# A change to a kernel

A Trainium2 kernel in Tile. Each change is traced through the code before it is run; then its result is given, and at the end why.

## The reference

~~~python
import jax, jax.numpy as jnp
from jax import lax
import numpy as np
D_MODEL = 1024
BATCH = 1
SEQ = 128
DEPTH = 2
DEC_BATCH = 1
DEC_SEQ = 512
PAST_LEN = 128
GRID_W = 64
N_MIXERS = 2
N_FOURIER_LAYERS = (DEPTH + 1) // 2
N_NA_LAYERS = DEPTH // 2
N_HEADS = 16
HEAD_DIM = D_MODEL // N_HEADS
N_FOURIER_GROUPS = 8
FOURIER_GROUP_DIM = D_MODEL // N_FOURIER_GROUPS
WIN_ROWS_MAX = 8
WIN_COLS = 16
D_FF = 2816
N_MOD = 9
RMS_EPS = 1e-6
kernel_name = "hybrid_fnet_natten_macaron_step"
def _rmsnorm(x, g):
    x32 = x.astype(jnp.float32)
    y = x32 * lax.rsqrt(jnp.mean(x32 * x32, axis=-1, keepdims=True) + RMS_EPS)
    return (y * g.astype(jnp.float32)).astype(x.dtype)
def _modulation(cond, w_mod, b_mod):
    m = jax.nn.silu(cond) @ w_mod + b_mod
    return m.reshape(cond.shape[0], N_MOD, D_MODEL)
def _modulated_prenorm(x, g, m, k):
    return _rmsnorm(x, g) * (1 + m[:, 3 * k + 1, None]) + m[:, 3 * k, None]
def _swiglu(h, w1, w2):
    gate, up = jnp.split(h @ w1, 2, axis=-1)
    return (jax.nn.silu(gate) * up) @ w2
def _half_ffn(x, m, k, g_pre, g_post, w1, w2):
    h = _modulated_prenorm(x, g_pre, m, k)
    return x + 0.5 * m[:, 3 * k + 2, None] * _rmsnorm(_swiglu(h, w1, w2), g_post)
def _fourier_mix(h, w_in, w_out):
    b, s, _ = h.shape
    u = (h @ w_in).reshape(b, s, N_FOURIER_GROUPS, FOURIER_GROUP_DIM)
    f = jnp.fft.fft2(u.astype(jnp.float32), axes=(1, 3), norm="ortho").real
    return f.astype(h.dtype).reshape(b, s, D_MODEL) @ w_out
def _split_heads(t):
    b, s, _ = t.shape
    return t.reshape(b, s, N_HEADS, HEAD_DIM).transpose(0, 2, 1, 3)
def _merge_heads(t):
    b, h, s, dh = t.shape
    return t.transpose(0, 2, 1, 3).reshape(b, s, h * dh)
def _qkv(h, w_qkv):
    q, k, v = jnp.split(h @ w_qkv, 3, axis=-1)
    return _split_heads(q) * (HEAD_DIM ** -0.5), _split_heads(k), _split_heads(v)
def _context_attention(q, k, v):
    s = jnp.einsum('bhqd,bhkd->bhqk', q, k).astype(jnp.float32)
    p = jax.nn.softmax(s, axis=-1).astype(v.dtype)
    return jnp.einsum('bhqk,bhkd->bhqd', p, v)
def _neighbourhood_attention(q, k, v, k_ctx, v_ctx, rpb, rows):
    b, h, s, dh = q.shape
    kh = min(WIN_ROWS_MAX, rows)
    qg = q.reshape(b, h, rows, GRID_W, dh)
    kg = k.reshape(b, h, rows, GRID_W, dh)
    vg = v.reshape(b, h, rows, GRID_W, dh)
    cols = jnp.arange(GRID_W)
    col_start = jnp.clip(cols - WIN_COLS // 2, 0, GRID_W - WIN_COLS)
    col_idx = col_start[:, None] + jnp.arange(WIN_COLS)[None, :]
    col_off = col_idx - cols[:, None] + (WIN_COLS - 1)
    n_loc = kh * WIN_COLS
    def row_block(r):
        rs = jnp.clip(r - kh // 2, 0, rows - kh)
        q_r = lax.dynamic_index_in_dim(qg, r, axis=2, keepdims=False)
        k_rows = lax.dynamic_slice_in_dim(kg, rs, kh, axis=2)
        v_rows = lax.dynamic_slice_in_dim(vg, rs, kh, axis=2)
        k_win = jnp.take(k_rows, col_idx, axis=3)
        v_win = jnp.take(v_rows, col_idx, axis=3)
        bias_rows = lax.dynamic_slice_in_dim(rpb, rs - r + (WIN_ROWS_MAX - 1), kh, axis=1)
        bias = jnp.take(bias_rows, col_off, axis=2).transpose(0, 2, 1, 3)
        s_loc = jnp.einsum('bhwd,bhiwjd->bhwij', q_r, k_win).astype(jnp.float32) + bias[None].astype(jnp.float32)
        s_ctx = jnp.einsum('bhwd,bhpd->bhwp', q_r, k_ctx).astype(jnp.float32)
        logits = jnp.concatenate([s_loc.reshape(b, h, GRID_W, n_loc), s_ctx], axis=-1)
        p = jax.nn.softmax(logits, axis=-1).astype(v.dtype)
        p_loc = p[..., :n_loc].reshape(b, h, GRID_W, kh, WIN_COLS)
        p_ctx = p[..., n_loc:]
        return (jnp.einsum('bhwij,bhiwjd->bhwd', p_loc, v_win)
                + jnp.einsum('bhwp,bhpd->bhwd', p_ctx, v_ctx))
    o = lax.map(row_block, jnp.arange(rows))
    return o.transpose(1, 0, 3, 2, 4).reshape(b, s, h * dh)
def setup_inputs(seed: int = 0) -> dict:
    key = jax.random.key(seed)
    ks = jax.random.split(key, 18)
    f32 = jnp.float32
    def nrm(k, shape, scale):
        return jax.random.normal(k, shape, f32) * scale
    return {
        "x_prompt": nrm(ks[0], (BATCH, SEQ, D_MODEL), 1.0),
        "x_sample": nrm(ks[1], (DEC_BATCH, DEC_SEQ, D_MODEL), 1.0),
        "cache_k": nrm(ks[2], (DEC_BATCH, N_NA_LAYERS, N_HEADS, PAST_LEN, HEAD_DIM), 1.0),
        "cache_v": nrm(ks[3], (DEC_BATCH, N_NA_LAYERS, N_HEADS, PAST_LEN, HEAD_DIM), 1.0),
        "c": nrm(ks[4], (DEC_BATCH, D_MODEL), 1.0),
        "c_ctx": nrm(ks[5], (D_MODEL,), 1.0),
        "w_mod": nrm(ks[6], (DEPTH, D_MODEL, N_MOD * D_MODEL), 0.5 * D_MODEL ** -0.5),
        "b_mod": nrm(ks[7], (DEPTH, N_MOD * D_MODEL), 0.01),
        "norm_pre": 1.0 + nrm(ks[8], (DEPTH, 3, D_MODEL), 0.02),
        "norm_post": 1.0 + nrm(ks[9], (DEPTH, 3, D_MODEL), 0.02),
        "ffn_w1": nrm(ks[10], (DEPTH, 2, D_MODEL, 2 * D_FF), D_MODEL ** -0.5),
        "ffn_w2": nrm(ks[11], (DEPTH, 2, D_FF, D_MODEL), D_FF ** -0.5),
        "four_w_in": nrm(ks[12], (N_FOURIER_LAYERS, D_MODEL, D_MODEL), D_MODEL ** -0.5),
        "four_w_out": nrm(ks[13], (N_FOURIER_LAYERS, D_MODEL, D_MODEL), D_MODEL ** -0.5),
        "na_w_qkv": nrm(ks[14], (N_NA_LAYERS, D_MODEL, 3 * D_MODEL), D_MODEL ** -0.5),
        "na_w_out": nrm(ks[15], (N_NA_LAYERS, D_MODEL, D_MODEL), D_MODEL ** -0.5),
        "na_rpb": nrm(ks[16], (N_NA_LAYERS, N_HEADS, 2 * WIN_ROWS_MAX - 1, 2 * WIN_COLS - 1), 0.02),
    }
def reference(x_prompt, x_sample, cache_k, cache_v, c, c_ctx, w_mod, b_mod, norm_pre, norm_post,
              ffn_w1, ffn_w2, four_w_in, four_w_out, na_w_qkv, na_w_out, na_rpb):
    rows = x_sample.shape[1] // GRID_W
    xp = x_prompt
    xs = x_sample
    new_k = []
    new_v = []
    for i in range(DEPTH):
        m_ctx = _modulation(c_ctx[None, :], w_mod[i], b_mod[i])
        m_lat = _modulation(c, w_mod[i], b_mod[i])
        xp = _half_ffn(xp, m_ctx, 0, norm_pre[i, 0], norm_post[i, 0], ffn_w1[i, 0], ffn_w2[i, 0])
        xs = _half_ffn(xs, m_lat, 0, norm_pre[i, 0], norm_post[i, 0], ffn_w1[i, 0], ffn_w2[i, 0])
        hp = _modulated_prenorm(xp, norm_pre[i, 1], m_ctx, 1)
        hs = _modulated_prenorm(xs, norm_pre[i, 1], m_lat, 1)
        j = i // N_MIXERS
        if i % N_MIXERS == 0:
            yp = _fourier_mix(hp, four_w_in[j], four_w_out[j])
            ys = _fourier_mix(hs, four_w_in[j], four_w_out[j])
        else:
            qp, kp, vp = _qkv(hp, na_w_qkv[j])
            new_k.append(kp)
            new_v.append(vp)
            yp = _merge_heads(_context_attention(qp, kp, vp)) @ na_w_out[j]
            qs, ks_, vs = _qkv(hs, na_w_qkv[j])
            ys = _neighbourhood_attention(qs, ks_, vs, cache_k[:, j], cache_v[:, j], na_rpb[j], rows) @ na_w_out[j]
        xp = xp + m_ctx[:, 5, None] * _rmsnorm(yp, norm_post[i, 1])
        xs = xs + m_lat[:, 5, None] * _rmsnorm(ys, norm_post[i, 1])
        xp = _half_ffn(xp, m_ctx, 2, norm_pre[i, 2], norm_post[i, 2], ffn_w1[i, 1], ffn_w2[i, 1])
        xs = _half_ffn(xs, m_lat, 2, norm_pre[i, 2], norm_post[i, 2], ffn_w1[i, 1], ffn_w2[i, 1])
    new_cache_k = jnp.stack(new_k, axis=1)
    new_cache_v = jnp.stack(new_v, axis=1)
    return (xp, xs, new_cache_k, new_cache_v)
_drawn_inputs = setup_inputs
def setup_inputs(seed=0):
    import zlib
    import numpy as np
    out = dict(_drawn_inputs(seed))
    spreads = {}
    factors = {'b_mod': 2.987, 'norm_post': 5.421, 'na_rpb': 8.0}
    for name, (base, spread) in spreads.items():
        noise = np.random.default_rng([zlib.crc32(name.encode()), seed]).standard_normal(out[name].shape)
        drawn = base * np.exp(spread * noise) if base else spread * noise
        out[name] = __import__('jax').numpy.asarray(drawn.astype(out[name].dtype))
    for name, factor in factors.items():
        out[name] = (out[name] * factor).astype(out[name].dtype)
    return out
~~~

## The kernel

This version passes the check below. Parts that the changes do not touch are left out, as marked.

~~~python
from contextlib import ExitStack
from functools import partial
import numpy as np
import concourse.bacc as bacc
import concourse.bass as bass
import concourse.tile as tile
from concourse import mybir
from concourse.bass_utils import run_bass_kernel_spmd
from concourse.masks import make_identity
F32 = mybir.dt.float32
F32R = mybir.dt.float32r
AF = mybir.ActivationFunctionType
ALU = mybir.AluOpType
PSUM = bass.MemoryType.PSUM
P = 128
D = 1024
NCH = D // P
LAT = 512
CTX = 128
TOK = LAT + CTX
HALF = TOK // 2
DEPTH = 2
DFF = 2816
NF = DFF // P
HEADS = 16
HD = 64
QUADS = 4
GRID_W = 64
ROWS = 8
WIN = 16
GROUP = 128
EPS = 1e-6
MASKED = -1e30
UNIT = 1024
NWU = 6
NRAW = 4
NBLK = 20
PE_MOD = 4
PE_AT = (0, 2, 3, 5)
SLICES = ((0, 4), (4, 8), (8, 12), (12, 16), (16, 22))
FAST = range(4, NF - 2)
BEHIND = (28, 20, 28, 28, 24, 0)
BANKS = {"main": 4, "score": 2, "turn": 1, "sum": 1}
TEMPS = {"square": (2, TOK), "total": (2, TOK), "rms": (2, 3 * P), "left": (4, 384), "right": (3, 384)}
SEGS = (
# ... lines 46 to 48 left out
SPAN = ((0, HALF), (HALF, TOK))
BOTH = ((0, 0), (1, 0), (0, 1), (1, 1))
BM = 896
KL = 640
QUERY_SEGS = (((0, HALF, 64),), ((HALF, 448, HALF + 64), (448, LAT, 0)))
KEY_SEGS = (((0, P, P), (P, HALF, 3 * P)), ((HALF, 384, HALF + 256), (384, LAT, 0)))
BLOCK_KEYS = (slice(0, 3), slice(3, 0, -1), slice(2, 5), slice(0, 5, 2))
BLOCK_BIAS = (slice(0, 5, 2), slice(3, 6), slice(4, 7), slice(3, 6))
TAKEN = (
    ((0, 448, 64, ((0, 3), (2, None))), (64, 0, 64, ((1, 0), (2, None)))),
    ((0, 64, P, ((0, 1), (1, None), (2, 0))),),
    ((0, 192, P, ((0, None), (1, 1), (2, 2))),),
    ((0, 320, P, ((0, 3), (1, None), (2, 2))),),
)
QKV_ORDER = [("q", 0), ("k", 0), ("q", 1), ("k", 1), ("v0", 1), ("v1", 1), ("v0", 0), ("v1", 0), ("v0", 1), ("v1", 1)]
for _c in range(2, NCH):
    QKV_ORDER += [("q", _c), ("k", _c)]
    if _c % 2 == 0 and _c > 2:
        QKV_ORDER += [("v0", _c // 2), ("v1", _c // 2)]
QKV = list(dict.fromkeys(QKV_ORDER))
def queries(pair, p0):
    return pair[0][:, p0 * LAT : (p0 + 1) * LAT]
class Hidden:
    def __init__(self, block, quads):
        self.new, self.quads, self.blocks = block, quads, {}
    def block(self, part, c, half):
        key = (part, c // 4, half) if self.quads else (part, c // 2)
        if key not in self.blocks:
            self.blocks[key] = self.new(F32R).rearrange("p (c t) -> p c t", c=4 if self.quads else 2)
        return self.blocks[key]
    def at(self, part, c, half, n=1):
        b = self.block(part, c, half)
        if self.quads:
            return b[:, c % 4 : c % 4 + n, :]
        lo, hi = SPAN[half]
        return b[:, c % 2 : c % 2 + n, lo:hi]
    def chunk(self, c, half):
        return self.at(0, c, half)[:, 0, :], self.at(1, c, half)[:, 0, :]
    def tokens(self, part, c, a, b):
        return self.block(part, c, 0)[:, c % 2, a:b]
class Kernel:
    def __init__(self, ctx, tc, io, subs=6):
        self.tc, self.nc, self.io, self.subs = tc, tc.nc, io, subs
        pool = lambda name, bufs, **k: ctx.enter_context(tc.tile_pool(name=name, bufs=bufs, **k))
# ... lines 93 to 106 left out
        self.now = 0.0
        self.side = [None, None]
        self.normed = [[True, True], [True, True]]
        self.woven = []
        self.latest = None
        self.xs = {}
        self.hs = {n: Hidden(self.ring, n % 3 != 1) for n in range(DEPTH * 3)}
        self.fast = {}
    def name(self, what):
        self.serial += 1
        return f"{what}_{self.serial}"
    def bank(self, kind="main"):
        return self.psum.tile([P, 512], F32, tag=kind, name=self.name(kind), bufs=BANKS[kind])
    def temp(self, kind):
        n, width = TEMPS[kind]
        return self.tmp.tile([P, width], F32, tag=kind, name=self.name(kind), bufs=n)
    def ring(self, dt):
        return self.blkp.tile([P, 2 * TOK], dt, tag="blk", name=self.name("ring"))
    def col(self, n):
        return self.small.tile([P, n], F32, tag=f"col{n}", name=self.name("col"))
    def raw_tile(self, src, width=UNIT):
        t = self.raw.tile([P, UNIT], F32, tag="raw", name=self.name("raw"))[:, :width]
        self.nc.sync.dma_start(out=t, in_=src)
        return t
    def unit(self, i, ahead=3):
        while self.sent <= min(i + ahead, len(self.units) - 1):
            self.split_done[self.sent] = self.send(*self.units[self.sent])
            self.sent += 1
        return self.split_done[i]
    def send(self, kind, src):
        nc, two, one = self.nc, slice(512, UNIT), slice(0, 512)
        at = slice(0, UNIT)
        if kind in ("plain", "block", "gate"):
            raw = self.raw_tile(src)
            self.fast["gate"] = raw
        elif kind == "sums":
            up, gate = self.raw_tile(src), self.fast["gate"]
            raw = self.raw.tile([P, UNIT], F32, tag="raw", name=self.name("sums"))
            nc.vector.tensor_tensor(raw[:, one], gate[:, one], up[:, one], op=ALU.add)
            nc.vector.tensor_tensor(up[:, one], up[:, one], up[:, two], op=ALU.add)
            nc.vector.tensor_tensor(raw[:, two], gate[:, one], up[:, one], op=ALU.add)
            self.fast["up"], self.fast["sums"] = up, raw
        elif kind == "up":
# ... lines 150 to 157 left out
        else:
            hi, lo = (self.wts.tile([P, UNIT], F32R, tag=tag, name=self.name(tag))[:, :n] for tag in ("hi", "lo"))
# ... lines 160 to 162 left out
        return hi, lo
    def behind(self, n=1):
        for _ in range(n):
            if self.background:
                self.background.pop(0)()
    def split(self, hi, lo, src):
        self.nc.scalar.activation(hi, src, AF.Copy)
        return self.nc.vector.tensor_tensor(lo, src, hi.bitcast(F32), op=ALU.subtract)
    def mm3(self, out, whi, wlo, xhi, xlo, start, stop, more=False):
        mm = partial(self.nc.tensor.matmul, skip_group_check=True) if more else self.nc.tensor.matmul
        mm(out, whi, xhi, start=start, stop=False)
        mm(out, whi, xlo, start=False, stop=False)
        self.latest = mm(out, wlo, xhi, start=False, stop=stop)
        self.tick(3 * 0.46 * max(256, out.free_size()))
    def tick(self, ns):
        self.now += ns
        for half in (0, 1):
            while self.side[half] and self.side[half][0] <= self.now:
                self.step(half)
        while self.woven and self.due <= self.now:
            self.due += self.pace
            self.woven.pop(0)()
    def step(self, half):
        due, gen = self.side[half]
        wait = next(gen, None)
        self.side[half] = None if wait is None else (max(due, 0) + wait, gen)
    def launch(self, half, gen, wait):
        assert self.side[half] is None
        self.normed[half] = [False, False]
        self.side[half] = (self.now + wait, gen)
    def finish(self, half):
        while self.side[half]:
            self.step(half)
    def proj(self, w, at, half, ktiles=NCH, kind="main"):
        ps = self.bank(kind)
        for k in range(ktiles):
            a = at(k)
            self.mm3(ps[:, :HALF], w[0][:, a : a + P], w[1][:, a : a + P], *self.h.chunk(k, half), k == 0, k == ktiles - 1)
        return ps
    def multi(self, ws, half):
        pss = [self.bank() for _ in ws]
        for k in range(NCH):
            a = k * P
            for w, ps in zip(ws, pss):
                self.mm3(ps[:, :HALF], w[0][:, a : a + P], w[1][:, a : a + P], *self.h.chunk(k, half),
                         k == 0, k == NCH - 1)
        return pss
    def setup(self):
        nc, io, keep = self.nc, self.io, self.keep
        self.y = keep.tile([P, NCH, TOK], F32, name="y")
        self.wide = keep.tile([P, 2, D], F32, name="wide")
        self.vec = keep.tile([P, DEPTH * 120], F32, name="vec")
        self.sk = keep.tile([P, NCH, 2], F32, name="sk")
        self.mod = keep.tile([P, DEPTH, 2, 72], F32, name="mod")
        self.coef = keep.tile([P, DEPTH, 3, 3, 2, NCH], F32, name="coef")
        self.ones = keep.tile([P, P], F32, name="ones")
        self.ident = keep.tile([P, P], F32, name="ident")
        self.eps = keep.tile([P, 1], F32, name="eps")
        self.junk = keep.tile([P, D], mybir.dt.bfloat16, name="junk")
# ... lines 222 to 237 left out
    def begin(self):
        nc, io = self.nc, self.io
# ... lines 240 to 249 left out
        ps = self.bank("turn")
        for n, (kind, j) in enumerate(order):
            if kind == "k" or len(late) >= 8:
                raw = self.ring(F32)[:, :UNIT]
            else:
                raw = self.wts.tile([P, UNIT], F32, tag=("hi", "lo")[len(late) % 2], name=self.name("first"))
# ... lines 256 to 282 left out
    def new_x(self, n):
        self.xs[n] = [self.ring(F32).rearrange("p (c t) -> p c t", c=2) for _ in range(NCH // 2)]
    def xpair(self, n, c, half):
        lo, hi = SPAN[half]
        return self.xs[n][c // 2][:, :, lo:hi]
    def bias_of(self, layer, idx):
        a = layer * 120 + idx * NCH
        return self.vec[:, a : a + NCH]
    def gain_of(self, layer, sub, post):
        a = layer * 120 + 72 + (24 if post else 0) + sub * NCH
        return self.vec[:, a : a + NCH]
    def gemv(self, raw, layer, j, conds=(0, 1)):
        for cond in conds:
            last = self.nc.vector.scalar_tensor_tensor(
                out=self.junk, in0=raw, scalar=1.0, in1=self.wide[:, cond, :],
                op0=ALU.mult, op1=ALU.mult, accum_out=self.mod[:, layer, cond, j : j + 1])
        return last
    def coefs(self, layer, idx, conds=(0, 1)):
        nc = self.nc
        sub, what = divmod(idx, 3)
        for cond in conds:
# ... lines 304 to 312 left out
            else:
                nc.vector.scalar_tensor_tensor(out=c, in0=m, scalar=1.0 if sub == 1 else 0.5,
                                               in1=self.gain_of(layer, sub, True), op0=ALU.mult, op1=ALU.mult)
    def pair(self, tile, c, half, n=2):
        lo, hi = SPAN[half]
        return tile[:, c : c + n, lo:hi]
    def sum_square(self, acc, src):
        nc = self.nc
        if acc is None:
            acc = self.temp("total").rearrange("p (c t) -> p c t", c=2)
            nc.scalar.activation(acc, src, AF.Square)
            return acc
        sq = self.temp("square").rearrange("p (c t) -> p c t", c=2)
        nc.scalar.activation(sq, src, AF.Square)
        nc.vector.tensor_tensor(acc, acc, sq, op=ALU.add)
        return acc
# ... lines 329 to 346 left out
    def inverse_rms(self, acc):
# ... lines 348 to 357 left out
        ps = self.bank("sum")
# ... lines 359 to 362 left out
        col = self.col(3)
# ... lines 364 to 366 left out
        ps = self.bank("sum")
# ... lines 368 to 376 left out
        return r
    def pre(self, layer, sub, half, acc=None):
        nc = self.nc
        first = acc is None
# ... lines 381 to 386 left out
        self.normed[half][1] = True
# ... lines 388 to 424 left out
        self.normed[half][0] = True
        return acc
    def ffn(self, layer, which, base, boundary):
# ... lines 428 to 431 left out
        quad = lambda t: t.rearrange("p (c t) -> p c t", c=4)
        def hidden(f, v, half):
            lo, hi = SPAN[half]
            self.split(g[f][:, 0, lo:hi], g[f][:, 1, lo:hi], v[:, :HALF])
# ... lines 436 to 461 left out
        def late(f, j, half):
# ... lines 463 to 476 left out
            return ps
        def part(i, k):
            return sums[i][0][:, k, :], sums[i][1][:, k, :]
        def combine(step):
            if step == 0:
                if n:
                    self.spilled = [self.dram.tile([P, 2 * TOK], F32, tag=f"spill{c}", name=self.name("spill"))
# ... lines 484 to 501 left out
        def w1_fast(f):
            g[f] = self.ring(F32R).rearrange("p (a t) -> p a t", a=2)
            u = base + self.w1_at[f]
            def product(ps, unit, at, x, start):
                w = self.unit(u + unit)
                for k in range(4):
                    a = at + k * P
                    self.mm3(ps[:, :HALF], w[0][:, a : a + P], w[1][:, a : a + P], *x(k), start and k == 0, k == 3, not start)
# ... lines 510 to 543 left out
        def seed(s, half, m):
            lo, hi = SPAN[half]
            ps = seeded[s, half, m] = self.bank()
            with self.tc.high_priority():
                nc.scalar.activation(ps[:, :HALF], self.y[:, m, lo:hi], AF.Copy)
# ... lines 549 to 563 left out
        for op, a, half in self.ffn_plan:
# ... lines 565 to 591 left out
        plan = []
        for half in (0, 1):
# ... lines 594 to 606 left out
        for half in (0, 1):
# ... lines 608 to 613 left out
        for op, v, half in plan:
# ... lines 615 to 626 left out
    def w2_tile(self, s, m, i):
        t = m * (SLICES[s][1] - SLICES[s][0]) + i
        return self.w2_at[s] + t // 8, t % 8 * P
    def list_units(self):
        io = self.io
        self.plan_ffn()
        self.bases = []
        for i in range(DEPTH):
            for sub in range(3):
                self.bases.append(len(self.units))
                if sub != 1:
                    for op, v, j in self.ffn_units:
                        if op == "w2":
                            self.units.append(("plain", io["w2"][i, sub // 2, v + j]))
                        elif op == "w1":
                            self.units.append(("block" if v in (3, NF - 1) else "plain", io["w1"][i, sub // 2, v, j]))
                        else:
                            self.units.append((op, None if v is None else io["w1"][i, sub // 2, v, j]))
                    continue
                if i == 0:
                    self.square_units("four_in")
                    self.units += [("plain", io["dft"][m]) for m in range(2)]
                    self.square_units("four_out")
                else:
                    self.units += [("plain", io["qkv"][QKV.index(key)]) for key in QKV_ORDER]
                    self.square_units("na_out")
    def square_units(self, name):
        self.units += [("block" if m >= NWU else "plain", self.io[name][m]) for m in range(NCH)]
    def out_proj(self, layer, base, boundary, rest=None):
        nc = self.nc
        acc = [None, None]
        order = [(m, h) for h in (0, 1) for m in range(NCH)]
        early = {}
        if rest:
            for k in range(NCH):
                if k == NCH - 1:
                    rest()
                for m, half in order[:4]:
                    if k == 0:
                        early[m, half] = self.bank()
                    w, a = self.unit(base + m), k * P
                    self.mm3(early[m, half][:, :HALF], w[0][:, a : a + P], w[1][:, a : a + P],
                             *self.h.chunk(k, half), k == 0, k == NCH - 1)
        for m, half in order:
            lo, hi = SPAN[half]
            ps = early.get((m, half)) or self.proj(self.unit(base + m), lambda k: k * P, half)
            y = self.y[:, m, lo:hi]
            nc.scalar.activation(y, ps[:, :HALF], AF.Copy)
            acc[half] = self.weigh(layer, 1, half, m, acc[half])
            if layer == 0 and half == 0 and m < 6:
                self.behind()
            if m == NCH - 1:
                boundary(half, acc[half])
    def fourier(self, base, boundary):
        nc = self.nc
        small = self.ring(F32)
# ... lines 683 to 713 left out
        for half in (0, 1):
# ... lines 715 to 744 left out
        def positions(g):
# ... lines 746 to 762 left out
            nc.vector.scalar_tensor_tensor(out=h.tokens(1, g, LAT, TOK), in0=pa[:, 384:512], scalar=fc,
                                           in1=h.tokens(0, g, LAT, TOK).bitcast(F32), op0=ALU.add, op1=ALU.subtract)
            self.split(h.tokens(0, g, 0, LAT), h.tokens(1, g, 0, LAT), y[:, :LAT])
        channels(0)
        for g in range(NCH):
# ... lines 768 to 770 left out
            if g < 6:
                self.behind()
        self.out_proj(0, base + NCH + 2, boundary)
    def weave(self, parts, ns):
        assert not self.woven
        self.woven = parts
        self.pace = ns / max(1, len(parts))
        self.due = self.now + self.pace
    def flush(self):
        while self.woven:
            self.woven.pop(0)()
    def attention(self, base, boundary):
        nc, io = self.nc, self.io
        self.cache = [self.ring(F32)[:, :D] for _ in range(2)]
        for i in range(2):
            nc.sync.dma_start(out=self.cache[i], in_=io["cache"][:, i])
        at = {key: base + n for n, key in enumerate(QKV_ORDER)}
        early = {key: base + QKV_ORDER.index(key) for key in QKV_ORDER}
        pairs, values, ctx_qk = {}, {}, {}
        def open_pair(c):
            pairs[c] = tuple(self.ring(F32R) for _ in range(3))
        sides = [(slice(64 * p0, 64 * p0 + 64), slice(64 - 64 * p0, 128 - 64 * p0)) for p0 in range(2)]
        def query(c, half, ps):
            qs = [queries(pairs[c], p0) for p0 in range(2)]
            base = SPAN[half][0]
            for lo, hi, to in QUERY_SEGS[half]:
                for p0, (rows, other) in enumerate(sides):
                    nc.scalar.activation(qs[p0][rows, to : to + hi - lo], ps[rows, lo - base : hi - base], AF.Copy,
                                         scale=HD ** -0.5)
            if half:
                ctx_qk[c] = self.temp("rms")
                for p0, (rows, other) in enumerate(sides):
                    q = ctx_qk[c][:, p0 * P : (p0 + 1) * P]
                    nc.gpsimd.memset(q[other], 0.0)
                    nc.scalar.activation(q[rows], ps[rows, LAT - HALF : HALF], AF.Copy, scale=HD ** -0.5)
            for lo, hi, to in QUERY_SEGS[half]:
                for p0, (rows, other) in enumerate(sides):
                    q = qs[p0][:, to : to + hi - lo]
                    nc.vector.scalar_tensor_tensor(out=q[other], in0=ps[rows, lo - base : hi - base], scalar=HD ** -0.5,
                                                   in1=q[rows].bitcast(F32), op0=ALU.mult, op1=ALU.subtract)
        def cached(c):
            for p0, (rows, other) in enumerate(sides):
                cache = self.cache[0][rows, c * P : (c + 1) * P]
                k = pairs[c][1 + p0][rows]
                nc.scalar.activation(k[:, 2 * P : 3 * P], cache, AF.Copy)
                nc.gpsimd.tensor_tensor(k[:, KL + 2 * P : KL + 3 * P], cache, k[:, 2 * P : 3 * P].bitcast(F32),
                                        op=ALU.subtract)
        def key(c, half, ps):
            ks = pairs[c][1:]
            base = SPAN[half][0]
            for lo, hi, to in KEY_SEGS[half]:
                for p0, (rows, other) in enumerate(sides):
                    nc.scalar.activation(ks[p0][rows, to : to + hi - lo], ps[rows, lo - base : hi - base], AF.Copy)
            for lo, hi, to in KEY_SEGS[half]:
                for p0, (rows, other) in enumerate(sides):
                    nc.vector.tensor_tensor(ks[p0][rows, KL + to : KL + to + hi - lo], ps[rows, lo - base : hi - base],
                                            ks[p0][rows, to : to + hi - lo].bitcast(F32), op=ALU.subtract)
            if half:
                kx = ctx_qk[c][:, 2 * P :]
                nc.vector.tensor_copy(kx, ps[:, LAT - HALF : HALF])
                nc.sync.dma_start(out=io["k_out"][c], in_=kx)
        def double(c):
            for p0, (rows, other) in enumerate(sides):
                k = pairs[c][1 + p0]
                nc.vector.tensor_copy(k[other], k[rows])
        def qk(c):
            open_pair(c)
            cached(c)
            for which, put in (("q", query), ("k", key)):
                for half in (0, 1):
                    ps = self.proj(self.unit(at[which, c]), lambda kk: kk * P, half)
                    with self.tc.high_priority():
                        put(c, half, ps)
            double(c)
        def v_tiles(quad, ts, at=at, bank="main"):
            if quad not in values:
                kind = ("total", "square")[quad % 2]
                values[quad] = [self.temp(kind).rearrange("p (t d) -> p t d", t=5) for _ in range(2)]
            w = [self.unit(at["v0", quad]), self.unit(at["v1", quad])]
            for t in ts:
                ps = self.bank(bank)
                for kk in range(NCH):
                    a = [self.h.tokens(part, kk, t * P, (t + 1) * P) for part in range(2)]
                    ww = w[kk // 4]
                    ws = slice((kk % 4) * 256, (kk % 4) * 256 + 256)
                    self.mm3(ps[:, :256], a[0], a[1], ww[0][:, ws], ww[1][:, ws], kk == 0, kk == NCH - 1)
                for i, v in enumerate(values[quad]):
                    nc.vector.tensor_copy(v[:, t, :], ps[:, i * P : (i + 1) * P])
                    if t == 4:
                        nc.sync.dma_start(out=io["v_out"][2 * quad + i], in_=v[:, t, :])
        for half in (0, 1):
            self.finish(half)
            if half == 0:
                for c in (0, 1):
                    open_pair(c)
                    cached(c)
            pss = self.multi([self.unit(base + i) for i in range(4)], half)
            for i, ps in enumerate(pss):
                with self.tc.high_priority():
                    (query, key)[i % 2](i // 2, half, ps)
            if half:
                double(0)
                double(1)
            for quad in (1, 0) if half == 0 else (0,):
                while half == 0 and not self.normed[1][1 - quad]:
                    self.step(1)
                v_tiles(quad, ((0, 1), (2, 3, 4))[half], at if half else early, "score")
        qk_ns, v_ns = 4 * 8 * 3 * 147.0, 5 * 8 * 3 * 118.0
        for c in range(NCH - 1):
            v_next = {0: 1, 3: 2, 5: 3}.get(c)
            self.weave(self.pair_parts(c, pairs[c], ctx_qk[c], values[c // 2][c % 2]),
                       (qk_ns if c else 0) + (v_ns if v_next else 0) - (0 if c else v_ns * 0.4))
            if c:
                qk(c + 1)
            if v_next:
                v_tiles(v_next, range(5) if c else (2, 3, 4))
            self.flush()
            self.behind(3 + (c < 3))
        parts = self.pair_parts(NCH - 1, pairs[NCH - 1], ctx_qk[NCH - 1], values[3][1])
        for c in range(NCH - 1):
            for half in (0, 1):
                self.split(self.h.at(0, c, half), self.h.at(1, c, half), self.pair(self.y, c, half, 1))
        self.weave(parts, 8000)
        def rest():
            self.flush()
            for half in (0, 1):
                self.split(self.h.at(0, NCH - 1, half), self.h.at(1, NCH - 1, half), self.pair(self.y, NCH - 1, half, 1))
        self.out_proj(1, base + len(QKV_ORDER), boundary, rest)
    def pair_parts(self, c, pair, qk, v):
        nc, io = self.nc, self.io
        ks = pair[1:]
        cache_v = self.cache[1][:, c * P : (c + 1) * P]
        state = {}
        def softmax(L, mx, w):
            sm = self.col(1)
            nc.vector.tensor_scalar_mul(mx, mx, -1.0)
            nc.scalar.activation(L[:, :w], state["in"], AF.Exp, bias=mx, accum_out=sm)
            nc.vector.reciprocal(sm, sm)
            nc.vector.tensor_scalar_mul(L[:, :w], L[:, :w], sm)
        def scores(p0, b):
            if b == 0:
                state["bm", p0] = self.raw_tile(io["bias"][2 * c + p0], BM)
            tiles = lambda x: x.rearrange("p (c t) -> p c t", t=P)
            ps = self.bank("score")
            o = tiles(ps[:, :384])
            q = queries(pair, p0)[:, b * P : (b + 1) * P]
            for part in range(2):
                nc.tensor.matmul(o, q, tiles(ks[p0])[:, 5 * part : 5 * part + 5][:, BLOCK_KEYS[b]],
                                 start=part == 0, stop=part == 1)
            L = self.temp("left")
            mx = self.col(1)
            nc.vector.tensor_tensor_reduce(out=tiles(L), in0=o, in1=tiles(state["bm", p0])[:, BLOCK_BIAS[b]],
                                           scale=1.0, scalar=-3e38, op0=ALU.add, op1=ALU.max, accum_out=mx)
            state["in"] = L
            softmax(L, mx, 384)
            state[p0, b] = L
        def turn(which, w):
            L = state.pop(which)
            pt = self.bank("turn")
            for i in range(w // P):
                nc.tensor.transpose(pt[:, i * P : (i + 1) * P], L[:, i * P : (i + 1) * P], self.ident)
            ptb = self.temp("right")
            nc.scalar.activation(ptb[:, :w], pt[:, :w], AF.Copy)
            state["t", which] = ptb
        def values(b):
            ptb = [state.pop(("t", (p0, b))) for p0 in range(2)]
            if b in (0, "c"):
                state["o"] = self.bank("sum")
            taken = ((0, 0, P, ((0, 4),)),) if b == "c" else TAKEN[b]
            for at, q0, nq, tiles in taken:
                for n, (i, k) in enumerate(tiles):
                    for p0 in range(2):
                        ds = slice(64 * p0, 64 * p0 + 64)
                        nc.tensor.matmul(state["o"][ds, q0 : q0 + nq], cache_v[:, ds] if k is None else v[:, k, ds],
                                         ptb[p0][:, i * P + at : i * P + at + nq], start=n == 0,
                                         stop=n == len(tiles) - 1)
            if b == 3:
                nc.vector.tensor_copy(self.y[:, c, :LAT], state["o"])
            if b == "c":
                nc.vector.tensor_copy(self.y[:, c, LAT:], state["o"][:, :P])
        def ctx_scores(p0):
            ps = self.bank("score")
            nc.tensor.matmul(ps[:, :P], qk[:, p0 * P : (p0 + 1) * P], qk[:, 2 * P :], start=True, stop=True)
            L = self.temp("left")
            mx = self.col(1)
            nc.vector.tensor_reduce(out=mx, in_=ps[:, :P], axis=mybir.AxisListType.X, op=ALU.max)
            state["in"] = ps[:, :P]
            softmax(L, mx, P)
            state[p0, "c"] = L
        blocks = [0, 1, 2, 3, "c"]
        both = lambda do: [partial(do, p0) for p0 in range(2)]
        parts = []
        for n in range(len(blocks) + 2):
            if n < len(blocks):
                b = blocks[n]
                parts += both(ctx_scores if b == "c" else lambda p0, b=b: scores(p0, b))
            if n >= 2:
                parts.append(partial(values, blocks[n - 2]))
            if 1 <= n <= len(blocks):
                b = blocks[n - 1]
                parts += both(lambda p0, b=b: turn((p0, b), P if b == "c" else 384))
        return parts
    def run(self):
        nc = self.nc
        self.list_units()
        self.setup()
        self.begin()
        for layer in range(DEPTH):
            for idx in range(9):
                if layer == 0 and idx < 2:
                    continue
                for f in range(NCH):
                    def job(layer=layer, idx=idx, f=f):
                        j = idx * NCH + f
                        self.gemv(self.raw_tile(self.io["w_mod_t"][layer, j]), layer, j)
                        if f == NCH - 1:
                            self.coefs(layer, idx)
                    self.background.append(job)
        for n in range(self.subs):
            layer, sub = divmod(n, 3)
            def chain(half, acc, n=n):
                last = n == self.subs - 1
                acc = yield from self.post(*divmod(n, 3), half, acc, last)
                if not last:
                    yield from self.pre(*divmod(n + 1, 3), half, acc)
            def boundary(half, acc, chain=chain):
                self.launch(half, chain(half, acc), 2000)
            self.h = self.hs[n]
            if sub == 1:
                self.xs[n + 1] = self.xs[n]
            if sub != 1:
                self.ffn(layer, sub // 2, self.bases[n], boundary)
            elif layer == 0:
                self.fourier(self.bases[n], boundary)
            else:
                self.attention(self.bases[n], boundary)
        assert self.subs < DEPTH * 3 or not self.background
        for half in (0, 1):
            self.finish(half)
def host_inputs(x_prompt, x_sample, cache_k, cache_v, c, c_ctx, w_mod, b_mod, norm_pre, norm_post,
                ffn_w1, ffn_w2, four_w_in, four_w_out, na_w_qkv, na_w_out, na_rpb):
    as_np = lambda a: np.asarray(a)
    cont = np.ascontiguousarray
    f32 = np.float32
    out = {}
    lat = as_np(x_sample).reshape(ROWS, GRID_W, D).transpose(1, 0, 2).reshape(LAT, D)
    x = np.concatenate([lat, as_np(x_prompt).reshape(CTX, D)], axis=0)
    out["x"] = cont(x.T.reshape(NCH, P, TOK).transpose(1, 0, 2))
    conds = np.stack([as_np(c).reshape(D), as_np(c_ctx).reshape(D)], axis=0)
    out["conds"] = cont(conds.reshape(2, NCH, P).transpose(2, 1, 0))
    out["cond_rows"] = conds
    vec = [np.concatenate([as_np(b_mod)[i].reshape(72, P), as_np(norm_pre)[i].reshape(24, P),
                           as_np(norm_post)[i].reshape(24, P)], axis=0) for i in range(DEPTH)]
    out["vec"] = cont(np.concatenate(vec, axis=0).T)
    wm = as_np(w_mod)
    out["w_mod_t"] = cont(wm.transpose(0, 2, 1).reshape(DEPTH, 72, P, D))
# ... lines 1027 to 1029 left out
    w2 = as_np(ffn_w2).reshape(DEPTH, 2, NF, P, NCH, P)
    parts = []
    for f0, f1 in SLICES:
        t = w2[:, :, f0:f1].transpose(0, 1, 4, 2, 3, 5).reshape(DEPTH, 2, f1 - f0, 8, P, P)
        parts.append(t.transpose(0, 1, 2, 4, 3, 5).reshape(DEPTH, 2, f1 - f0, P, UNIT))
    out["w2"] = cont(np.concatenate(parts, axis=2))
    square = lambda w, n: w.reshape(NCH, P, n, P).transpose(2, 1, 0, 3).reshape(n, P, UNIT)
    out["four_in"] = cont(square(as_np(four_w_in)[0], NCH))
    out["four_out"] = cont(square(as_np(four_w_out)[0], NCH))
# ... lines 1039 to 1041 left out
    wv = qkv[:, 2 * D :].reshape(2, 4, P, 4, 256).transpose(3, 0, 2, 1, 4).reshape(4, 2, P, UNIT)
    out["qkv"] = cont(np.stack([{"q": wq, "k": wk, "v0": wv[:, 0], "v1": wv[:, 1]}[kind][j] for kind, j in QKV]))
    ck = as_np(cache_k)[0, 0].reshape(NCH, 2, CTX, HD).transpose(1, 3, 0, 2).reshape(P, D)
    cv = as_np(cache_v)[0, 0].transpose(1, 0, 2).reshape(CTX, D)
    out["cache"] = cont(np.stack([ck, cv], axis=1))
    rpb = as_np(na_rpb)[0]
    bm = np.full((HEADS, P, BM), MASKED, f32)
# ... lines 1049 to 1052 left out
        for key0, tiles, col in (end, (0, (640, 384), 8 + qi // ROWS), (0, (640, 768), 8 + qi // ROWS)):
# ... lines 1054 to 1077 left out
OUTS = {"x_out": (P, NCH, TOK), "k_out": (NCH, P, CTX), "v_out": (NCH, CTX, P)}
def host_outputs(r):
    x = r["x_out"].transpose(1, 0, 2).reshape(D, TOK).T
    y_prompt = x[LAT:].reshape(1, CTX, D)
    y_sample = x[:LAT].reshape(GRID_W, ROWS, D).transpose(1, 0, 2).reshape(1, LAT, D)
    new_k = r["k_out"].reshape(HEADS, HD, CTX).transpose(0, 2, 1).reshape(1, 1, HEADS, CTX, HD)
    new_v = r["v_out"].reshape(NCH, CTX, 2, HD).transpose(0, 2, 1, 3).reshape(1, 1, HEADS, CTX, HD)
    return tuple(np.ascontiguousarray(a) for a in (y_prompt, y_sample, new_k, new_v))
def build(arrays, subs=6):
    nc = bacc.Bacc("TRN2", target_bir_lowering=False, num_devices=1, dynamic_dma_scratch_size=1024)
    io = {k: nc.dram_tensor(f"in_{k}", a.shape, mybir.dt.from_np(a.dtype), kind="ExternalInput").ap()
          for k, a in arrays.items()}
    for k, s in OUTS.items():
        io[k] = nc.dram_tensor(k, s, F32, kind="ExternalOutput").ap()
    with tile.TileContext(nc) as tc, ExitStack() as ctx:
        Kernel(ctx, tc, io, subs).run()
    return nc
def kernel(**inputs):
    arrays = host_inputs(**inputs)
    nc = build(arrays)
    r = run_bass_kernel_spmd(nc, [{f"in_{k}": a for k, a in arrays.items()}], core_ids=[0])
    return host_outputs(r.results[0])
~~~

## The check

Each version is built for the chip and then run in the instruction-level simulator with its race detector on. The run must end, and the outputs must be finite and agree with the reference within bounds. A version can fail by a data race, a semaphore race, a deadlock, NaN or inf, wrong values, a read of memory that it has not written, or a refusal by the build. The simulator fills memory that was never written with NaN and refuses most reads of bytes that still belong to an earlier tile. Tile gives a tile its slot at its first write; tiles of one tag take their slots in the order in which the code first writes them, while other ready work may be reordered; a deadlock over slots is found when the kernel is built.

## Change 1, to the kernel above

~~~diff
--- before.py
+++ after.py
@@ -63,8 +63,8 @@
 QKV_ORDER = [("q", 0), ("k", 0), ("q", 1), ("k", 1), ("v0", 1), ("v1", 1), ("v0", 0), ("v1", 0), ("v0", 1), ("v1", 1)]
 for _c in range(2, NCH):
     QKV_ORDER += [("q", _c), ("k", _c)]
-    if _c % 2 == 0 and _c > 2:
-        QKV_ORDER += [("v0", _c // 2), ("v1", _c // 2)]
+    if _c in (3, 5):
+        QKV_ORDER += [("v0", _c // 2 + 1), ("v1", _c // 2 + 1)]
 QKV = list(dict.fromkeys(QKV_ORDER))
 def queries(pair, p0):
     return pair[0][:, p0 * LAT : (p0 + 1) * LAT]
@@ -842,6 +842,11 @@
                     with self.tc.high_priority():
                         put(c, half, ps)
             double(c)
+        def v_out(quad, t, ps):
+            for i, v in enumerate(values[quad]):
+                nc.vector.tensor_copy(v[:, t, :], ps[:, i * P : (i + 1) * P])
+                if t == 4:
+                    nc.sync.dma_start(out=io["v_out"][2 * quad + i], in_=v[:, t, :])
         def v_tiles(quad, ts, at=at, bank="main"):
             if quad not in values:
                 kind = ("total", "square")[quad % 2]
@@ -854,86 +859,120 @@
                     ww = w[kk // 4]
                     ws = slice((kk % 4) * 256, (kk % 4) * 256 + 256)
                     self.mm3(ps[:, :256], a[0], a[1], ww[0][:, ws], ww[1][:, ws], kk == 0, kk == NCH - 1)
-                for i, v in enumerate(values[quad]):
-                    nc.vector.tensor_copy(v[:, t, :], ps[:, i * P : (i + 1) * P])
-                    if t == 4:
-                        nc.sync.dma_start(out=io["v_out"][2 * quad + i], in_=v[:, t, :])
-        for half in (0, 1):
-            self.finish(half)
-            if half == 0:
-                for c in (0, 1):
-                    open_pair(c)
-                    cached(c)
-            pss = self.multi([self.unit(base + i) for i in range(4)], half)
-            for i, ps in enumerate(pss):
-                with self.tc.high_priority():
-                    (query, key)[i % 2](i // 2, half, ps)
-            if half:
-                double(0)
-                double(1)
-            for quad in (1, 0) if half == 0 else (0,):
-                while half == 0 and not self.normed[1][1 - quad]:
-                    self.step(1)
-                v_tiles(quad, ((0, 1), (2, 3, 4))[half], at if half else early, "score")
-        qk_ns, v_ns = 4 * 8 * 3 * 147.0, 5 * 8 * 3 * 118.0
+                v_out(quad, t, ps)
+        def products(jobs, half=None):
+            todo = []
+            for job in jobs:
+                if job[0] == "v":
+                    quad, t = job[1:]
+                    todo.append((self.bank("score"), [self.unit(early["v0", quad]), self.unit(early["v1", quad])], t))
+                else:
+                    todo.append((self.bank(), self.unit(early[job]), None))
+            for k in range(NCH):
+                for ps, w, t in todo:
+                    if t is None:
+                        a = k * P
+                        self.mm3(ps[:, :HALF], w[0][:, a : a + P], w[1][:, a : a + P], *self.h.chunk(k, half),
+                                 k == 0, k == NCH - 1)
+                    else:
+                        a = [self.h.tokens(part, k, t * P, (t + 1) * P) for part in range(2)]
+                        ws = slice((k % 4) * 256, (k % 4) * 256 + 256)
+                        self.mm3(ps[:, :256], *a, w[k // 4][0][:, ws], w[k // 4][1][:, ws], k == 0, k == NCH - 1)
+            with self.tc.high_priority():
+                for job, (ps, w, t) in zip(jobs, todo):
+                    if t is None:
+                        {"q": query, "k": key}[job[0]](job[1], half, ps)
+                    else:
+                        v_out(job[1], t, ps)
+        steps = self.attend(pairs, ctx_qk, values)
+        period = lambda c: [part for step in steps[5 * c : 5 * c + 5] for part in step]
+        qk_ns, v_ns = 4 * 8 * 3 * 147.0, 8 * 3 * 118.0
+        self.finish(0)
+        for c in (0, 1):
+            open_pair(c)
+            cached(c)
+        products([("q", 0), ("k", 0), ("q", 1), ("k", 1)], 0)
+        for quad in (1, 0):
+            while not self.normed[1][1 - quad]:
+                self.step(1)
+            v_tiles(quad, (0, 1), early, "score")
+        self.finish(1)
+        products([("q", 0), ("k", 0), ("v", 0, 3), ("v", 0, 4)], 1)
+        double(0)
+        v_tiles(0, (2,), early, "score")
+        plan = {0: (1, (2, 3, 4)), 2: (2, (0, 1)), 3: (2, (2, 3, 4)), 4: (3, (0, 1)), 5: (3, (2, 3, 4))}
         for c in range(NCH - 1):
-            v_next = {0: 1, 3: 2, 5: 3}.get(c)
-            self.weave(self.pair_parts(c, pairs[c], ctx_qk[c], values[c // 2][c % 2]),
-                       (qk_ns if c else 0) + (v_ns if v_next else 0) - (0 if c else v_ns * 0.4))
+            quad, ts = plan.get(c, (0, ()))
+            self.weave(period(c), (qk_ns if c else qk_ns / 2) + len(ts) * v_ns)
+            if c in (3, 5):
+                v_tiles(quad, ts)
             if c:
                 qk(c + 1)
-            if v_next:
-                v_tiles(v_next, range(5) if c else (2, 3, 4))
+            else:
+                for which, put in (("q", query), ("k", key)):
+                    ps = self.proj(self.unit(early[which, 1]), lambda kk: kk * P, 1)
+                    with self.tc.high_priority():
+                        put(1, 1, ps)
+                double(1)
+            if ts and c not in (3, 5):
+                v_tiles(quad, ts)
             self.flush()
-            self.behind(3 + (c < 3))
-        parts = self.pair_parts(NCH - 1, pairs[NCH - 1], ctx_qk[NCH - 1], values[3][1])
         for c in range(NCH - 1):
             for half in (0, 1):
                 self.split(self.h.at(0, c, half), self.h.at(1, c, half), self.pair(self.y, c, half, 1))
-        self.weave(parts, 8000)
+        self.weave([part for step in steps[5 * NCH - 5 :] for part in step], 9000)
         def rest():
             self.flush()
             for half in (0, 1):
                 self.split(self.h.at(0, NCH - 1, half), self.h.at(1, NCH - 1, half), self.pair(self.y, NCH - 1, half, 1))
         self.out_proj(1, base + len(QKV_ORDER), boundary, rest)
-    def pair_parts(self, c, pair, qk, v):
+    def attend(self, pairs, ctx_qk, v):
         nc, io = self.nc, self.io
-        ks = pair[1:]
-        cache_v = self.cache[1][:, c * P : (c + 1) * P]
         state = {}
-        def softmax(L, mx, w):
+        def softmax(w, key, L, mx, src, sign):
             sm = self.col(1)
-            nc.vector.tensor_scalar_mul(mx, mx, -1.0)
-            nc.scalar.activation(L[:, :w], state["in"], AF.Exp, bias=mx, accum_out=sm)
+            nc.scalar.activation(L[:, :w], src, AF.Exp, bias=mx, scale=sign, accum_out=sm)
             nc.vector.reciprocal(sm, sm)
-            nc.vector.tensor_scalar_mul(L[:, :w], L[:, :w], sm)
-        def scores(p0, b):
+            state[key] = L, sm, w
+        def scores(c, b, p0):
             if b == 0:
                 state["bm", p0] = self.raw_tile(io["bias"][2 * c + p0], BM)
             tiles = lambda x: x.rearrange("p (c t) -> p c t", t=P)
             ps = self.bank("score")
             o = tiles(ps[:, :384])
-            q = queries(pair, p0)[:, b * P : (b + 1) * P]
+            q = queries(pairs[c], p0)[:, b * P : (b + 1) * P]
             for part in range(2):
-                nc.tensor.matmul(o, q, tiles(ks[p0])[:, 5 * part : 5 * part + 5][:, BLOCK_KEYS[b]],
-                                 start=part == 0, stop=part == 1)
+                k = tiles(pairs[c][1 + p0])[:, 5 * part : 5 * part + 5]
+                nc.tensor.matmul(o, q, k[:, BLOCK_KEYS[b]], start=part == 0, stop=part == 1)
             L = self.temp("left")
             mx = self.col(1)
             nc.vector.tensor_tensor_reduce(out=tiles(L), in0=o, in1=tiles(state["bm", p0])[:, BLOCK_BIAS[b]],
-                                           scale=1.0, scalar=-3e38, op0=ALU.add, op1=ALU.max, accum_out=mx)
-            state["in"] = L
-            softmax(L, mx, 384)
-            state[p0, b] = L
-        def turn(which, w):
-            L = state.pop(which)
+                                           scale=-1.0, scalar=3e38, op0=ALU.add, op1=ALU.min, accum_out=mx)
+            softmax(384, (c, b, p0), L, mx, L, -1.0)
+        def ctx_scores(c, b, p0):
+            ps = self.bank("score")
+            qk = ctx_qk[c]
+            nc.tensor.matmul(ps[:, :P], qk[:, p0 * P : (p0 + 1) * P], qk[:, 2 * P :], start=True, stop=True)
+            L = self.temp("left")
+            mx = self.col(1)
+            nc.vector.tensor_reduce(out=mx, in_=ps[:, :P], axis=mybir.AxisListType.X, op=ALU.max)
+            nc.vector.tensor_scalar_mul(mx, mx, -1.0)
+            softmax(P, (c, b, p0), L, mx, ps[:, :P], 1.0)
+        def scale(c, b):
+            for p0 in range(2):
+                L, sm, w = state[c, b, p0]
+                nc.scalar.activation(L[:, :w], L[:, :w], AF.Copy, scale=sm)
+        def turn(c, b, p0):
+            L, sm, w = state.pop((c, b, p0))
             pt = self.bank("turn")
             for i in range(w // P):
                 nc.tensor.transpose(pt[:, i * P : (i + 1) * P], L[:, i * P : (i + 1) * P], self.ident)
             ptb = self.temp("right")
             nc.scalar.activation(ptb[:, :w], pt[:, :w], AF.Copy)
-            state["t", which] = ptb
-        def values(b):
-            ptb = [state.pop(("t", (p0, b))) for p0 in range(2)]
+            state["t", c, b, p0] = ptb
+        def take(c, b):
+            ptb = [state.pop(("t", c, b, p0)) for p0 in range(2)]
+            cache_v = self.cache[1][:, c * P : (c + 1) * P]
             if b in (0, "c"):
                 state["o"] = self.bank("sum")
             taken = ((0, 0, P, ((0, 4),)),) if b == "c" else TAKEN[b]
@@ -941,35 +980,30 @@
                 for n, (i, k) in enumerate(tiles):
                     for p0 in range(2):
                         ds = slice(64 * p0, 64 * p0 + 64)
-                        nc.tensor.matmul(state["o"][ds, q0 : q0 + nq], cache_v[:, ds] if k is None else v[:, k, ds],
+                        nc.tensor.matmul(state["o"][ds, q0 : q0 + nq],
+                                         cache_v[:, ds] if k is None else v[c // 2][c % 2][:, k, ds],
                                          ptb[p0][:, i * P + at : i * P + at + nq], start=n == 0,
                                          stop=n == len(tiles) - 1)
             if b == 3:
                 nc.vector.tensor_copy(self.y[:, c, :LAT], state["o"])
             if b == "c":
                 nc.vector.tensor_copy(self.y[:, c, LAT:], state["o"][:, :P])
-        def ctx_scores(p0):
-            ps = self.bank("score")
-            nc.tensor.matmul(ps[:, :P], qk[:, p0 * P : (p0 + 1) * P], qk[:, 2 * P :], start=True, stop=True)
-            L = self.temp("left")
-            mx = self.col(1)
-            nc.vector.tensor_reduce(out=mx, in_=ps[:, :P], axis=mybir.AxisListType.X, op=ALU.max)
-            state["in"] = ps[:, :P]
-            softmax(L, mx, P)
-            state[p0, "c"] = L
-        blocks = [0, 1, 2, 3, "c"]
-        both = lambda do: [partial(do, p0) for p0 in range(2)]
-        parts = []
+        blocks = [(c, b) for c in range(NCH) for b in (0, 1, 2, 3, "c")]
+        steps = []
         for n in range(len(blocks) + 2):
+            parts = []
             if n < len(blocks):
-                b = blocks[n]
-                parts += both(ctx_scores if b == "c" else lambda p0, b=b: scores(p0, b))
-            if n >= 2:
-                parts.append(partial(values, blocks[n - 2]))
-            if 1 <= n <= len(blocks):
-                b = blocks[n - 1]
-                parts += both(lambda p0, b=b: turn((p0, b), P if b == "c" else 384))
-        return parts
+                c, b = blocks[n]
+                parts += [partial(ctx_scores if b == "c" else scores, c, b, p0) for p0 in range(2)]
+            before = partial(scale, *blocks[n - 1]) if 1 <= n <= len(blocks) else None
+            after = partial(take, *blocks[n - 2]) if n >= 2 else None
+            parts.append(lambda both=(before, after): [do() for do in both if do])
+            if before:
+                parts += [partial(turn, *blocks[n - 1], p0) for p0 in range(2)]
+            if n < 35 and (n % 5 < 3 or n in (3, 8, 13)):
+                parts.append(self.behind)
+            steps.append(parts)
+        return steps
     def run(self):
         nc = self.nc
         self.list_units()
~~~

### Trace

1. The hunks, in order.
 - `QKV_ORDER`: the quad 2 weights move to after k3 and the quad 3 weights to after k5. Weight units (tags raw, hi, lo) are affected.
 - `v_out` is split out of `v_tiles`.
 - `products` interleaves q, k and v products over "main" and "score" banks.
 - The driver: half 1 of q1 and k1 moves into period 0. V tiles follow `plan`. Parts come from `steps`, in slices of five.
 - The final splits of `self.y` into `self.h` keep their loop. The last weave takes `steps[35:]`.
 - `attend` replaces `pair_parts`: softmax with a negated logit, `scale` on ScalarE one step later, `take` two steps later, one pipeline across all pairs, `behind` inside the steps.

2. Unit order. Indices are q0 k0 q1 k1 = 0–3, v quad 1 = 4,5, quad 0 = 6,7, quad 1 again = 8,9, q2 k2 q3 k3 = 10–13, quad 2 = 14,15, q4–k5 = 16–19, quad 3 = 20,21, q6–k7 = 22–25. That is 26 entries, as before (10+12+4).
 Use: c=0 takes 2,3 then 8,9; c=2 takes 12,13,14,15; c=3 takes 14,15,16,17; c=5 takes 20,21,22,23; c=6 takes 24,25. From c=1 on, this never goes backwards. The host packs `qkv` by the same `QKV` list, so content follows index.

3. Do units 2 and 3, now read later, block units 8 to 10? The slot counts of hi and lo are left out. The late readers are the q1 and k1 products into free "main" banks. Their evacuation needs `ctx_qk[1] = self.temp("rms")`, the second of two slots. They need nothing from period 0, so they can be scheduled while units 8 to 10 wait. No cycle shows in the printed lines.

4. `products([("q", 0), ("k", 0), ("v", 0, 3), ("v", 0, 4)], 1)`: two main and two score banks, eight k trips, start at k=0 and stop at k=7 in each bank. `v_out` then writes t=3 and t=4, and the t=4 slice is sent out. `v_tiles(0, (2,), ...)` completes quad 0 before period 0 begins. `self.finish(1)` stands before all half-1 reads. Quad 1 gets t=0,1 early and 2,3,4 in c=0, ahead of pair 2.

5. The softmax sign. `scale=-1.0, scalar=3e38, op0=ALU.add, op1=ALU.min` should give L = -(s+bias) and mx = -max, if scale multiplies the sum. Exp with `scale=-1.0` and bias mx is then exp(s+bias-max), and a masked entry of +1e30 becomes 0. The Trainium skill does not say where this instruction applies its scale, so this rests on the reading of the name. Context scores keep the max and the multiplication by -1, with sign 1.0.

6. `nc.scalar.activation(L[:, :w], L[:, :w], AF.Copy, scale=sm)`: the Trainium skill's page on ScalarE's activation LUTs allows scale as a `[128,1]` pointer operand, and sm is `[P, 1]` in SBUF. The reciprocal precedes it through the tile dependence on sm.

7. Do col1 slots run out, now that sm lives until the next step? Its count is left out. The holder, `scale(n-1)`, depends only on its own L and sm, already complete by data, so it can run and free the slot even when the scores of step n wait. "left" needs two tiles of step n and two of n-1, which is 4 of 4; `turn` frees the older pair. "right" holds at most two untaken tiles when `take` precedes `turn`, against 3.

8. Value slots: `values[2]` replaces `values[0]` under "total" in c=2. The last reads of `values[0]` are pair 1's takes. Blocks (1,3) and (1,"c") are numbers 8 and 9, taken at steps 10 and 11, at the start of period 2 and during qk(3). Their inputs do not depend on quad 2. The same holds for quad 3 against pair 3, at steps 20 and 21.

9. `behind` count: n<35 with n%5<3 gives 21, plus n=3,8,13 gives 24. The old loop gave seven times three plus three, also 24. The assertion about background sees the same total.

10. The pipeline's tail. There are 40 blocks and 42 steps. `after = partial(take, *blocks[n - 2])` puts the take of block number i at step i+2. For pair c, block 3 is number 5c+3, taken at step 5c+5; block "c" is number 5c+4, taken at step 5c+6. `period(c)` covers steps 5c to 5c+4. So the y writes of pair c always fall in the following period.
 For pair 0 these are steps 5 and 6, in period 1. For pair 3 they are steps 20 and 21, in period 4. For pair 6 they are steps 35 and 36.

11. Who reads `self.y[:, 6]`, and when? After the loop over c=0..6, flushed through step 34, comes `for c in range(NCH - 1):` with `self.split(self.h.at(0, c, half), self.h.at(1, c, half), self.pair(self.y, c, half, 1))`. Its last trip is c=6, both halves. Only afterwards does `self.weave([part for step in steps[5 * NCH - 5 :] ...])` queue steps 35 to 41.
 `nc.vector.tensor_copy(self.y[:, c, :LAT], state["o"])` for pair 6 is therefore issued after the split that should read it, and so is the context copy. Does `rest` redo chunk 6? It splits `NCH - 1` only, chunk 7. Nothing repairs chunk 6.

12. What does the early split read? `self.y` is one kept tile. Layer 0's `out_proj` writes `y = self.y[:, m, lo:hi]` for every m, 6 included, so the bytes hold an older value: written and finite. Tile keeps conflicting accesses to the same bytes in program order, so the later copy waits for the split as a write after read, with no race. Chunk 6 of the attention output, heads 12 and 13, is replaced for all 640 tokens by the older value in `self.y`.

13. Consequence: k trip 6 of `out_proj` multiplies `na_w_out` by wrong rows, an eighth of the contraction. The RMS norm does not cancel this, and the norm_post gains are large. Both x outputs move far beyond rounding on every schedule. k_out and v_out are unaffected.

14. Weighing. The slot questions of steps 3 and 7 close on data independence, and the scale semantics of step 5 are only possible trouble. The order in steps 10 to 12 is certain, so the forecast is a run that ends with finite but wrong outputs, from the split of chunk 6 ahead of its takes at steps 35 and 36.

Verdict before the run: it gives wrong values (chance of passing: 3 in 100).

### Result

The version gave wrong values.

~~~text
output 0 (1, 128, 1024): relative error 4.718e-01 (under 2e-2 is asked for); farthest at (0, 42, 291): 16.069778442382812 for 1.2829736471176147
output 1 (1, 512, 1024): relative error 6.396e-01 (under 2e-2 is asked for); farthest at (0, 89, 738): -6.547557353973389 for 12.362201690673828
output 2 (1, 1, 16, 128, 64): relative error 1.718e-06 (under 2e-2 is asked for); farthest at (0, 0, 9, 30, 52): -4.000898838043213 for -4.000909805297852
output 3 (1, 1, 16, 128, 64): relative error 1.711e-06 (under 2e-2 is asked for); farthest at (0, 0, 8, 30, 23): -3.0299367904663086 for -3.0299489498138428
~~~

## Trying a fix

Steps 11 to 13 found it: pair 6 reaches `self.y` in steps 35 and 36, after the split that reads chunk 6. Outputs 0 and 1, at 4.718e-01 and 6.396e-01, are the two x results; outputs 2 and 3, near 1.7e-06, are the caches. The split must follow step 36, yet precede k trip 6, which makes `rest` too late.

~~~diff
--- before.py
+++ after.py
@@ -918,8 +918,12 @@
                 v_tiles(quad, ts)
             self.flush()
-        for c in range(NCH - 1):
+        def deliver(c):
             for half in (0, 1):
                 self.split(self.h.at(0, c, half), self.h.at(1, c, half), self.pair(self.y, c, half, 1))
-        self.weave([part for step in steps[5 * NCH - 5 :] for part in step], 9000)
+        for c in range(NCH - 2):
+            deliver(c)
+        tail = steps[5 * NCH - 5 :]
+        tail.insert(2, [partial(deliver, NCH - 2)])
+        self.weave([part for step in tail for part in step], 9000)
         def rest():
             self.flush()
~~~

The tail has 30 parts at a pace of 300. The split is the eleventh, due at 3300, so it is issued after the eighth `mm3` of 441.6, in trip k=1, well before trip 6. It takes no new tile, so slot counts stay. The finite outputs speak for `scale=-1.0` multiplying the masked sum. A smaller numeric fault hidden under the large error remains possible, but nothing printed points to one. Chance of passing: 90 in 100.

The patched version passed the check.

By the printed code the split of chunk 6, eleventh of the 30 woven parts, now follows pair 6's last take and precedes `out_proj`'s trip k=6, and the pass bears out that this order was the fault; the patched version was not run on a chip. The finite outputs of the failing run were weaker evidence for `scale=-1.0` than the try says: with the scale left off the sum, a row with a masked entry would have a minimum near -1e30, its masked entries would give exp(0) = 1, and the result would be finite and wrong. The values that agree in the passing run are what support the reading. It cures the fault and keeps the single pipeline. That split now sits inside the weave, so its place before trip 6 rests on the 9000 given to `weave`, not on a `flush`. No other printed place needs mending.

## Why change 1 failed

The rule is Tile's: it keeps the written order of a read and a later write of the same bytes, so a consumer written before its producer reads the older value, and no race is reported. In the first kernel the same loop was safe: `pair_parts` drained each pair with `len(blocks) + 2` trips, and `self.flush()` emptied it before the loop. A chip would read the older value too, since the program itself is ordered wrongly.

The trace in hindsight. The forecast was right, and steps 10 to 12 decided it. Step 2 says that from c=1 on the unit order never goes backwards, which is not exact: c=3 asks for 14 again after 15, and c=5 for 20 again after 21. Those units are only held longer, and the forecast did not rest on it. Step 5 rested on a reading of where `scale` applies; steps 3 and 7 closed with slot counts left out. The patched version keeps the negated softmax, the new unit order and the same holding of `sm`, so its pass settles those doubts for the simulator. Step 13's claim that `k_out` and `v_out` are unaffected was borne out by the failing run.

To carry over. When a per-item pipeline that drained itself is merged into one across items, list for each consumer the step in which its last producer is now issued, above all for the items whose last steps the pipeline's lag carries past the point where the consumer is written.
